# A change to a kernel

A Trainium2 kernel in Tile. Each change is traced through the code before it is run; then its result is given, and at the end why.

## The inputs

From the reference program:

~~~python
D_MODEL = 1024
BATCH = 1
SEQ = 512
DEPTH = 1
CHUNK = 64
EPS = 1e-6
NEG_INF = -1e30
ATT_HEADS = 8
ATT_HEAD_DIM = 64
ATT_WIDTH = ATT_HEADS * ATT_HEAD_DIM
LEFT_CHUNKS = 8
BAND_CHUNKS = LEFT_CHUNKS + 1
BAND = BAND_CHUNKS * CHUNK
REL_MAX = 128
REL_BUCKETS = (CHUNK - 1) + REL_MAX + 1
SSM_WIDTH = D_MODEL - ATT_WIDTH
SSM_GROUP = 16
SSM_GROUPS = SSM_WIDTH // SSM_GROUP
SSM_STATE = 64
MIX_WIDTH = ATT_WIDTH + SSM_WIDTH
IN_WIDTH = 3 * ATT_WIDTH + SSM_WIDTH
MEM_LEN = 256
MEM_HEADS = 4
MEM_HEAD_DIM = D_MODEL // MEM_HEADS
PEER_HEADS = 8
PEER_KEYS = 128
PEER_EXPERTS = PEER_KEYS * PEER_KEYS
PEER_TOPK = 16
PEER_QDIM = 256
PEER_BLOCK = 128
kernel_name = 'hybrid_chunkattn_s5_peer_block'
~~~

The reference program's inputs, by name, type and shape:

~~~text
x: float32 [1, 512, 1024]
mem: float32 [1, 256, 1024]
norm_mix_g: float32 [1, 1024]
w_in: float32 [1, 1024, 2048]
att_q_g: float32 [1, 64]
att_k_g: float32 [1, 64]
rel_bias: float32 [1, 8, 192]
ssm_lam_re: float32 [1, 32, 64]
ssm_lam_im: float32 [1, 32, 64]
ssm_log_step: float32 [1, 32]
ssm_b_re: float32 [1, 32, 64, 16]
ssm_b_im: float32 [1, 32, 64, 16]
ssm_c_re: float32 [1, 32, 16, 64]
ssm_c_im: float32 [1, 32, 16, 64]
ssm_d: float32 [1, 32, 16]
ssm_w_glu: float32 [1, 512, 512]
ssm_b_glu: float32 [1, 512]
att_out_g: float32 [1, 512]
ssm_out_g: float32 [1, 512]
w_out: float32 [1, 1024, 1024]
norm_mem_g: float32 [1, 1024]
norm_memkv_g: float32 [1, 1024]
w_mem_q: float32 [1, 1024, 1024]
w_mem_k: float32 [1, 1024, 1024]
w_mem_v: float32 [1, 1024, 1024]
mem_q_g: float32 [1, 256]
mem_k_g: float32 [1, 256]
w_mem_o: float32 [1, 1024, 1024]
norm_peer_g: float32 [1, 1024]
w_peer_q: float32 [1, 1024, 2048]
peer_keys: float32 [1, 8, 2, 128, 128]
peer_u: float32 [1, 16384, 1024]
peer_v: float32 [1, 16384, 1024]
~~~

## The kernel

This version passes the check below. Parts that the changes do not touch are left out, as marked.

~~~python
from contextlib import ExitStack
import numpy as np
import concourse.bass as bass
import concourse.tile as tile
from concourse import mybir
from concourse.masks import make_identity
F32 = mybir.dt.float32
F32R = mybir.dt.float32r
BF16 = mybir.dt.bfloat16
FP16 = mybir.dt.float16
I32 = mybir.dt.int32
U32 = mybir.dt.uint32
AF = mybir.ActivationFunctionType
OP = mybir.AluOpType
AX = mybir.AxisListType
PSUM = bass.MemoryType.PSUM
DRAM = bass.MemoryType.DRAM
EPS = 1e-6
NEG = -1e30
NEG_BIG = -3.0e38
TWO_PI = 6.283185307179586
C1 = 6.28125
C2 = 0.0019350051879882812
C3 = TWO_PI - C1 - C2
MAGIC = 12582912.0
VEC = {}
_o = 0
for _n, _w in (("gatt", 4), ("gssm", 4), ("bglu", 4), ("gmq", 2), ("gmk", 2), ("gaq", 1), ("gak", 1),
               ("lstep", 16), ("lre", 16), ("lim", 16)):
    VEC[_n] = (_o, _w)
    _o += _w
NVEC = _o
NB8 = 10
PLAN = 'im012kK34g5v6V7'
POG = 0
LK = "v"
LV = "gv"
LO = "gv"
LM = "g"
LG = "v"
LQ = "g"
NSB = 3
NPT = 3
QT = 'ggaaagga'
NT_ = "s"
OT = "ss"
BANKS = {"g": 2, "s": 2, "a": 4}
class Ctx:
    pass
def setup(tc, es):
    c = Ctx()
    c.alt = 0
    c.nc = nc = tc.nc
    c.V, c.S, c.G, c.P = nc.vector, nc.scalar, nc.gpsimd, nc.tensor
    pool = lambda n, **k: es.enter_context(tc.tile_pool(name=n, **k))
    c.cp, c.ps, c.wp, c.tp, c.dr = (pool("cp", bufs=1), pool("ps", bufs=1, space=PSUM), pool("wp", bufs=1),
                                    pool("tmp", bufs=2), pool("dr", bufs=1, space=DRAM))
    V, S, G, P = c.V, c.S, c.G, c.P
    c.ident = c.cp.tile([128, 128], F32, name="ident")
    make_identity(nc, c.ident)
    c.eps = c.cp.tile([128, 1], F32, name="eps")
    G.memset(c.eps, EPS)
    c.ones = c.cp.tile([128, 2], F32, name="ones")
    G.memset(c.ones, 1.0)
    c.mhalf = c.cp.tile([128, 4], F32, name="mhalf")
    G.memset(c.mhalf, -0.5)
    c.X0 = c.cp.tile([128, 1024], F32, name="X0")
    c.h2 = c.dr.tile([4, 128, 1024], F32, name="h2")
    def pst(tag, name):
        return c.ps.tile([128, 512], F32, tag="ps" + tag, name=name, bufs=BANKS[tag])
    def t2(name, w=512, dt=F32):
        return c.tp.tile([128, w], dt, tag="t2", name=name, bufs=6)
    def t4(name, dt=F32, w=1024):
        return c.tp.tile([128, w], dt, tag="t4", name=name, bufs=4)
    def small(name, shape, dt=F32, bufs=4):
        return c.tp.tile(shape, dt, tag=name, name=name, bufs=bufs)
    def p8(shape, name, dt):
        return c.cp.tile(shape, dt, tag="p8", name=name, bufs=4)
    def vc(name, i=None):
        o, w = VEC[name]
        return c.vec[:, o:o + w] if i is None else c.vec[:, o + i:o + i + 1]
    def load_split(src, leng=None):
        if isinstance(leng, str):
            c.alt += 1
            leng = None if leng[c.alt % len(leng)] == "v" else G
        sh = list(src.shape)
        raw = c.wp.tile(sh, F32, tag="wraw", name="wraw", bufs=3)
        nc.sync.dma_start(raw, src)
        hi = c.wp.tile(sh, F32R, tag="whi", name="whi", bufs=4)
        lo = c.wp.tile(sh, F32R, tag="wlo", name="wlo", bufs=4)
        S.activation(hi, raw, AF.Copy)
        leng = leng or V
        ins = leng.tensor_tensor(lo, raw, hi, op=OP.subtract).ins
        if leng is G:
            c.lo_ins = ins
        c.split_ins = ins
        return hi, lo
    def rpow(dst, src, scale):
        n = src.shape[1]
        v = small("rv", [128, 4])
        V.tensor_scalar(v[:, :n], src, scale, EPS, op0=OP.mult, op1=OP.add)
        G.tensor_tensor(dst, v[:, :n], c.mhalf[:, :n], op=OP.pow)
    def mm3(out, lhs, rhs, first, last):
        P.matmul(out, lhs[0], rhs[0], start=first, stop=False)
        P.matmul(out, lhs[0], rhs[1], start=False, stop=False)
        P.matmul(out, lhs[1], rhs[0], start=False, stop=last)
    def gemmT(out, src, XT, leng=None):
        w = load_split(src, leng)
        for k in range(8):
            mm3(out, [t[:, k] for t in w], [t(k) for t in XT], k == 0, k == 7)
    def gemmT2(outs, srcs, XT, halves, leng=None):
        ws = [load_split(s, leng) for s in srcs]
        for h in halves:
            t_ = slice(h * 256, h * 256 + 256)
            for out, w in zip(outs, ws):
                for k in range(8):
                    mm3(out[:, t_], [t[:, k] for t in w], [t(k)[:, t_] for t in XT], k == 0, k == 7)
    def gemmN(srcs, XT, blocks, evac, k0=0, leng=None):
        ws = [[load_split(s, leng or G) for s in col] for col in srcs]
        for b in blocks:
            for ct, col in enumerate(ws):
                pv = pst("g", "pv")
                nk = 2 * len(col)
                for k in range(nk):
                    mm3(pv, [t(k0 + k)[:, b * 128:(b + 1) * 128] for t in XT], [t[:, k % 2] for t in col[k // 2]],
                        k == 0, k == nk - 1)
                evac(b, ct, pv)
    def gemmK(srcs, XT, blocks, evac, tag="g", leng=None):
        pvs = [pst(tag, "pv") for _ in blocks]
        for i, s in enumerate(srcs):
            w = load_split(s, leng or G)
            for b, pv in zip(blocks, pvs):
                for k in range(2):
                    mm3(pv, [t(2 * i + k)[:, b * 128:(b + 1) * 128] for t in XT], [t[:, k] for t in w],
                        i == 0 and k == 0, i == len(srcs) - 1 and k == 1)
        for b, pv in zip(blocks, pvs):
            evac(b, 0, pv)
    def norm_T(src, blocks, gain, hl, keep=None, gb=None):
        if gb is None:
            gb = t4("gb")
            nc.sync.dma_start(gb, gain.partition_broadcast(128))
        for b in blocks:
            xn = t4("xn")
            ss = small("nss", [128, 2])
            S.activation(xn, src(b), AF.Square, accum_out=ss[:, 0:1])
            rpow(ss[:, 1:2], ss[:, 0:1], 1.0 / 1024)
            V.scalar_tensor_tensor(xn, src(b), ss[:, 1:2], gb, op0=OP.mult, op1=OP.mult)
            if keep:
                keep(b, xn)
            for half in range(2):
                pt = pst("s", "ntp")
                for q in range(4):
                    k = half * 4 + q
                    P.transpose(pt[:, q * 128:(q + 1) * 128], xn[:, k * 128:(k + 1) * 128], c.ident)
                pt3 = pt.rearrange("p (k t) -> p k t", k=4)
                hi, lo = hl[0].part(half, b), hl[1].part(half, b)
                S.activation(hi, pt3, AF.Copy)
                c.nt_ins = V.tensor_tensor(lo, pt3, hi, op=OP.subtract).ins
    for f in (pst, t2, t4, small, p8, vc, load_split, rpow, mm3, gemmT, gemmT2, gemmN, gemmK, norm_T):
        setattr(c, f.__name__, f)
    return c
class Rows:
    def __init__(self, make, name, w=512):
        self.make, self.name, self.w, self.n, self.tl = make, name, w, 2048 // w, {}
    def tile(self, i):
        if i not in self.tl:
            self.tl[i] = self.make([128, self.n, self.w], f"{self.name}{i}", F32R)
        return self.tl[i]
    def __call__(self, k):
        return self.tile(k // self.n)[:, k % self.n]
    def part(self, half, b):
        k = half * 4
        return self.tile(k // self.n)[:, k % self.n:k % self.n + 4, b * 128:(b + 1) * 128]
def pair(make, name, w=512):
    return Rows(make, name + "h", w), Rows(make, name + "l", w)
def front(tc, I, c):
    nc, V, S, G, P, cp, tp = c.nc, c.V, c.S, c.G, c.P, c.cp, c.tp
    pst, t2, t4, small, vc, rpow, mm3, gemmT, gemmN, norm_T = (
        c.pst, c.t2, c.t4, c.small, c.vc, c.rpow, c.mm3, c.gemmT, c.gemmN, c.norm_T)
    ident, ones, load_split = c.ident, c.ones, c.load_split
    with tc.tile_pool(name="f1", bufs=1) as f1:
        def b8(shape, name, dt=F32):
            return f1.tile(shape, dt, tag="b8", name=name, bufs=NB8)
        def fx(name, shape, dt=F32):
            return f1.tile(shape, dt, name=name)
        c.vec = fx("vec", [128, NVEC])
        xr = I["x"].rearrange("(b p) d -> b p d", p=128)
        def load_x(h, gb=None):
            for b in range(4):
                nc.sync.dma_start(h[b // 2][:, b % 2], xr[b])
                if b == 0 and gb is not None:
                    nc.sync.dma_start(gb, I["gmix"].partition_broadcast(128))
            return lambda b: h[b // 2][:, b % 2]
        gb = b8([128, 1024], "gb")
        h = [b8([128, 2, 1024], f"h{i}") for i in range(2)]
        x = load_x(h, gb)
        tab = b8([128, 8, 256], "tab")
        s5 = tab[:, 0:4].rearrange("p a (g c) -> p a g c", g=16)
        Bb = tab[:, 4:6].rearrange("p a (g c) -> p a g c", g=16)
        nci = tab[:, 6].rearrange("p (g c) -> p g c", g=16)
        AR = tab[:, 7, 0:128].rearrange("p (a g j) -> p a g j", a=2, g=16)
        XT = pair(c.p8, "XT")
        norm_T(x, range(4), None, XT, gb=gb)
        Us = c.dr.tile([4, 512, 128], F32, name="Us")
        Ug = b8([128, 16, 128], "Ug")
        pus = [pst("g", "pu") for _ in range(2)]
        c.gemmT2(pus, [I["w_u"][m] for m in range(2)], XT, (0, 1), G)
        nc.sync.dma_start(c.vec, I["vec"])
        nc.sync.dma_start(tab[:, 0:4], I["s5"])
        dsk = fx("dsk", [32, 16])
        nc.sync.dma_start(dsk, I["ssm_d"])
        for m in range(4):
            if m < 2:
                pu = pus[m]
            else:
                pu = pst("g", "pu")
                gemmT(pu, I["w_u"][m], XT, V)
            uT = t2("uT").rearrange("p (j c) -> p j c", j=4)
            S.activation(uT, pu.rearrange("p (c j) -> p j c", j=4), AF.Copy)
            nc.sync.dma_start(Us[:, m * 128:(m + 1) * 128, :].rearrange("j p c -> p j c"), uT)
        for a in range(2):
            for j in range(4):
                nc.scalar.dma_start(Ug[64 * a + 16 * j:64 * a + 16 * j + 16],
                                    Us[j].rearrange("(g a ch) c -> a ch g c", a=2, ch=16)[a])
        AP_r, AP_i = fx("AP_r", [128, 16, 5]), fx("AP_i", [128, 16, 5])
        fr, fi, rho_r, rho_i, mag4 = [fx(n, [128, 16]) for n in ("fr", "fi", "rho_r", "rho_i", "mag4")]
        sc = [fx(f"sc{i}", [128, 16]) for i in range(8)]
        T = G.tensor_tensor
        def cmul(T, or_, oi, ar, ai, br, bi, t0, t1):
            T(t0, ar, br, op=OP.mult)
            T(t1, ai, bi, op=OP.mult)
            T(or_, t0, t1, op=OP.subtract)
            T(t0, ar, bi, op=OP.mult)
            T(t1, ai, br, op=OP.mult)
            T(oi, t0, t1, op=OP.add)
        step, th, mg, n_, r_, den = sc[0], sc[1], sc[2], sc[3], sc[4], sc[5]
        lr, li = vc("lre"), vc("lim")
        S.activation(step, vc("lstep"), AF.Exp)
        V.tensor_tensor(th, li, step, op=OP.mult)
        V.tensor_tensor(mg, lr, step, op=OP.mult)
        S.activation(mg, mg, AF.Exp)
        for off, dst in ((0.0, rho_i), (0.25, rho_r)):
            V.tensor_scalar(n_, th, 1.0 / TWO_PI, off, op0=OP.mult, op1=OP.add)
            V.tensor_scalar(n_, n_, MAGIC, None, op0=OP.add)
            V.tensor_scalar(n_, n_, MAGIC, None, op0=OP.subtract)
            V.scalar_tensor_tensor(r_, n_, -C1, th, op0=OP.mult, op1=OP.add)
            V.scalar_tensor_tensor(r_, n_, -C2, r_, op0=OP.mult, op1=OP.add)
            V.scalar_tensor_tensor(r_, n_, -C3, r_, op0=OP.mult, op1=OP.add)
            if off:
                V.tensor_scalar(r_, r_, TWO_PI / 4, None, op0=OP.add)
# ... lines 251 to 255 left out
        V.tensor_tensor(a_r, mg, rho_r, op=OP.mult)
        V.tensor_tensor(a_i, mg, rho_i, op=OP.mult)
        zr = n_
        V.tensor_scalar(zr, a_r, 1.0, None, op0=OP.subtract)
        V.tensor_tensor(den, lr, lr, op=OP.mult)
        V.tensor_tensor(r_, li, li, op=OP.mult)
        V.tensor_tensor(den, den, r_, op=OP.add)
        V.reciprocal(den, den)
        t0, t1 = sc[6], sc[7]
        V.tensor_tensor(t0, zr, lr, op=OP.mult)
        V.tensor_tensor(t1, a_i, li, op=OP.mult)
        V.tensor_tensor(t0, t0, t1, op=OP.add)
        V.tensor_tensor(fr, t0, den, op=OP.mult)
        V.tensor_tensor(t0, a_i, lr, op=OP.mult)
        V.tensor_tensor(t1, zr, li, op=OP.mult)
        V.tensor_tensor(t0, t0, t1, op=OP.subtract)
        V.tensor_tensor(fi, t0, den, op=OP.mult)
        sm0, sm1 = [tab[:, 7, o:o + 64].rearrange("p (g j) -> p g j", g=16) for o in (128, 192)]
# ... lines 274 to 279 left out
        V.tensor_tensor(mag4, mg, mg, op=OP.mult)
        V.tensor_tensor(mag4, mag4, mag4, op=OP.mult)
# ... lines 282 to 284 left out
        BB = c.X0.rearrange("p (a g c) -> p a g c", a=2, g=16)
# ... lines 286 to 291 left out
        def diag(T, dst, x, y, op):
            for a in range(2):
                r = slice(64 * a, 64 * a + 64)
                G.memset(dst[r, :, 64 * (1 - a):64 * (1 - a) + 64], 0.0)
                T(dst[r, :, r].rearrange("p g (j c) -> p g j c", j=4), x[r], y[r], op=op)
        def w4(n, g=16):
            return t4(n)[:, :g * 64].rearrange("p (g j c) -> p g j c", g=g, j=4)
# ... lines 299 to 301 left out
        V.tensor_tensor(w0, cr, pr, op=OP.mult)
        V.tensor_tensor(w1, ci, pi, op=OP.mult)
        diag(V.tensor_tensor, CAr, w0, w1, OP.add)
        w0, w1 = w4("w0"), w4("w1")
        V.tensor_tensor(w0, cr, pi, op=OP.mult)
        V.tensor_tensor(w1, ci, pr, op=OP.mult)
# ... lines 308 to 315 left out
        def square_unit():
            V.tensor_tensor(s0, r4[:, 0], r4[:, 0], op=OP.mult)
            V.tensor_tensor(s1, r4[:, 1], r4[:, 1], op=OP.mult)
            V.tensor_tensor(nr, r4[:, 0], r4[:, 1], op=OP.mult)
            V.tensor_tensor(r4[:, 0], s0, s1, op=OP.subtract)
            V.tensor_scalar(r4[:, 1], nr, 2.0, None, op0=OP.mult)
            V.tensor_tensor(s0, r4[:, 0], r4[:, 0], op=OP.mult)
            V.tensor_tensor(s1, r4[:, 1], r4[:, 1], op=OP.mult)
            V.tensor_tensor(s0, s0, s1, op=OP.add)
            V.tensor_scalar(s0, s0, -0.5, 1.5, op0=OP.mult, op1=OP.add)
            V.tensor_tensor(r4[:, 0], r4[:, 0], s0, op=OP.mult)
            V.tensor_tensor(r4[:, 1], r4[:, 1], s0, op=OP.mult)
        for _ in range(2):
            square_unit()
        Tr, Ti = b8([128, 16, 128], "Tr"), b8([128, 16, 128], "Ti")
        V.memset(Tr[:, :, 0:1], 1.0)
        V.memset(Ti[:, :, 0:1], 0.0)
        n = 1
        while n < 128:
            tt0, tt1 = [t4(n__)[:, :16 * n].rearrange("p (g c) -> p g c", g=16) for n__ in ("tt0", "tt1")]
            sh = [128, 16, n]
            cmul(V.tensor_tensor, Tr[:, :, n:2 * n], Ti[:, :, n:2 * n], Tr[:, :, 0:n], Ti[:, :, 0:n],
# ... lines 338 to 341 left out
        def make_Mn(hf):
            s_ = slice(hf * 8, hf * 8 + 8)
            T = V.tensor_tensor if hf == 0 else G.tensor_tensor
            sh = [128, 8, 4, 16]
            w2 = lambda n: t2(n).rearrange("p (g j c) -> p g j c", g=8, j=4)
            m_ = [t4(f"Mn{hf}").rearrange("p (g n) -> p g n", g=8) for _ in range(2)]
            br, bi = [Bb[:, h, s_].unsqueeze(2).broadcast_to(sh) for h in range(2)]
            ar, ai = [AR[:, h, s_].unsqueeze(3).broadcast_to(sh) for h in range(2)]
            w0, w1 = w2("w0"), w2("w1")
            T(w0, br, ar, op=OP.mult)
            T(w1, bi, ai, op=OP.mult)
            diag(T, m_[0], w0, w1, OP.subtract)
            w0, w1 = w2("w0"), w2("w1")
            T(w0, br, ai, op=OP.mult)
            T(w1, bi, ar, op=OP.mult)
            diag(T, m_[1], w0, w1, OP.add)
            return m_
        Mn = make_Mn(0)
        id2 = fx("id2", [32, 2, 16])
        nc.sync.dma_start(id2, I["id2"])
        Kc = b8([32, 16, 128], "Kc")
        Mx = b8([128, 16, 128], "Mx")
        def local():
            G.memset(Mx, 0.0)
            dd = t4("dd")[:32, :512].rearrange("p (g a c) -> p g a c", g=16, a=2)
            shd = [32, 16, 2, 16]
            G.tensor_tensor(dd, id2.unsqueeze(1).broadcast_to(shd),
                            dsk.unsqueeze(2).unsqueeze(3).broadcast_to(shd), op=OP.mult)
            for q in range(4):
                pt = pst("a", "kps")
                for z in range(4):
                    o = pt[:32, z * 128:(z + 1) * 128]
                    P.matmul(o, BB[:, 0, q * 4 + z], CAr[:, q * 4 + z], start=True, stop=False)
                    P.matmul(o, BB[:, 1, q * 4 + z], CAi[:, q * 4 + z], start=False, stop=True)
                S.activation(Kc[:, q * 4:q * 4 + 4].rearrange("p a b -> p (a b)"), pt[:32, :], AF.Copy)
            k0 = Kc.rearrange("p g (a j c) -> p g a j c", a=2, j=4)[:, :, :, 0]
            V.tensor_tensor(k0, k0, dd, op=OP.add)
            for a in range(2):
                for j in range(4):
                    r = 64 * a + 16 * j
                    (nc.sync if j % 2 else nc.scalar).dma_start(
                        Mx[r:r + 16, :, r:64 * a + 64], Kc[16 * a:16 * a + 16, :, 64 * a:64 * a + 64 - 16 * j])
        def min_T(hf, Mn):
            m_ = [t4("MT").rearrange("p (g n) -> p g n", g=8) for _ in range(2)]
            for h in range(2):
                for q in range(2):
                    pt = pst("a", "mtp")
                    for z in range(4):
                        P.transpose(pt[:, z * 128:(z + 1) * 128],
                                    Mn[h][:, q * 4 + z], ident)
                    S.activation(m_[h][:, q * 4:q * 4 + 4].rearrange("p a b -> p (a b)"), pt, AF.Copy)
            return m_
        XX = []
        def a2(name):
            return f1.tile([128, 512], F32, tag="asb", name=name, bufs=NSB)
        def p2(name):
            return f1.tile([128, 512], F32, tag="apt", name=name, bufs=NPT)
        def scan(q, MT):
            pb = [pst("s", "pb") for _ in range(2)]
            s_ = slice(q * 4, q * 4 + 4)
            v3 = lambda a: a.rearrange("p (g c) -> p g c", g=4)
            for h in range(2):
                for z in range(4):
                    P.matmul(pb[h][:, z * 128:(z + 1) * 128], MT[h][:, q % 2 * 4 + z], Ug[:, q * 4 + z], start=True, stop=True)
            X = t4("XX").rearrange("p (h g c) -> p h g c", h=2, g=4)
            XX.append(X)
            G.memset(X[:, :, :, 0:1], 0.0)
            br, bi = v3(pb[0]), v3(pb[1])
            tr, ti = Tr[:, s_], Ti[:, s_]
            x0, x1, zr_, zi_ = [v3(f(n_)) for n_, f in (("x0", p2), ("x1", p2), ("zr", a2), ("zi", a2))]
            V.tensor_tensor(x0, br, tr, op=OP.mult)
            V.tensor_tensor(x1, bi, ti, op=OP.mult)
            V.tensor_tensor(zr_, x0, x1, op=OP.add)
            V.tensor_tensor(x0, bi, tr, op=OP.mult)
            V.tensor_tensor(x1, br, ti, op=OP.mult)
            V.tensor_tensor(zi_, x0, x1, op=OP.subtract)
            for z in (zr_, zi_):
                for g in range(4):
                    V.tensor_tensor_scan(z[:, g], mag4[:, q * 4 + g:q * 4 + g + 1].broadcast_to([128, 128]), z[:, g], 0.0,
                                         op0=OP.mult, op1=OP.add)
            n_ = slice(0, 127)
            T = V.tensor_tensor
            T(x0, zr_, tr, op=OP.mult)
            T(x1, zi_, ti, op=OP.mult)
            T(X[:, 0, :, 1:128], x0[:, :, n_], x1[:, :, n_], op=OP.subtract)
            T(x0, zr_, ti, op=OP.mult)
            T(x1, zi_, tr, op=OP.mult)
            T(X[:, 1, :, 1:128], x0[:, :, n_], x1[:, :, n_], op=OP.add)
        def readout(q):
            py = pst("s", "py")
            for z in range(4):
                g = q * 4 + z
                X = XX[q]
                o = py[:, z * 128:(z + 1) * 128]
                P.matmul(o, Mx[:, g], Ug[:, g], start=True, stop=False)
                P.matmul(o, CAr[:, g], X[:, 0, z], start=False, stop=False)
                P.matmul(o, CAi[:, g], X[:, 1, z], start=False, stop=True)
            S.activation(Ug[:, q * 4:q * 4 + 4].rearrange("p g c -> p (g c)"), py, AF.Copy)
        yT = []
        def relay():
            Ys = c.dr.tile([32, 16, 4, 128], F32, name="Ys")
            for a in range(2):
                for j in range(4):
                    (nc.sync if j % 2 else nc.scalar).dma_start(
                        Ys.rearrange("(g a) ch j c -> a j ch g c", a=2)[a, j], Ug[64 * a + 16 * j:64 * a + 16 * j + 16])
            yT.append(b8([128, 4, 512], "yT"))
            nc.scalar.dma_start(yT[0], Ys.rearrange("(m g) ch j c -> (g ch) m (j c)", m=4))
        qk = [b8([128, 4, 512], n_) for n_ in ("qT", "kT")]
        gq8 = fx("gq8", [128, 1])
        V.tensor_scalar(gq8, vc("gaq", 0), 0.125, None, op0=OP.mult)
        ind = fx("ind", [128, 4, 8])
        nc.sync.dma_start(ind, I["ind"])
        sel, selr = t2("sel")[:8], f1.tile([8, 512], F32R, tag="bt", name="selr", bufs=2)
        nc.sync.dma_start(sel, I["sel"])
        V.tensor_copy(selr, sel)
        pns = []
        for i in range(2):
            pn = pst("a", "pn")
            for m in range(4):
                pq = pst("g", "pq")
                gemmT(pq, I["w_qk"][i * 4 + m], XT, V)
                sq = t2("sq")
                S.activation(sq, pq, AF.Square)
                S.activation(qk[i][:, m], pq, AF.Copy, scale=vc("gak", 0) if i else gq8)
                P.matmul(pn[:8], ind[:, m], sq, start=m == 0, stop=m == 3)
            pns.append(pn)
            if i == 0:
                local()
                MT = min_T(0, Mn)
                scan(0, MT)
            else:
                scan(1, MT)
                Mn = make_Mn(1)
                readout(0)
                readout(1)
                MT = min_T(1, Mn)
                scan(2, MT)
        rhl = []
        for pn in pns:
            vr, rs, nw = [t2(n_)[:8] for n_ in ("vr", "rs", "nw")]
            V.tensor_scalar(vr, pn[:8], 1.0 / 64, EPS, op0=OP.mult, op1=OP.add)
            S.activation(rs, vr, AF.Ln)
            S.activation(rs, rs, AF.Exp, scale=-0.5)
            V.tensor_tensor(nw, rs, rs, op=OP.mult)
            V.tensor_tensor(nw, nw, vr, op=OP.mult)
            V.tensor_scalar(nw, nw, -0.5, 1.5, op0=OP.mult, op1=OP.add)
            V.tensor_tensor(rs, rs, nw, op=OP.mult)
            rh, rl = t2("rh", 512, F32R)[:8], t2("rl", 512, F32R)[:8]
            V.tensor_copy(rh, rs)
            V.tensor_tensor(rl, rs, rh, op=OP.subtract)
            rhl.append((rh, rl))
        vN = b8([128, 4, 512], "vN")
        gemmN([[I["w_v"][i] for i in range(4)]], XT, range(4), lambda b, ct, p: S.activation(vN[:, b], p, AF.Copy), leng=V)
        scan(3, MT)
        readout(2)
        readout(3)
        relay()
        for i, (rh, rl) in enumerate(rhl):
            for m in range(4):
                pbc = pst("a", "pbc")
                P.matmul(pbc, selr[:, m * 128:(m + 1) * 128], rh, start=True, stop=False)
                P.matmul(pbc, selr[:, m * 128:(m + 1) * 128], rl, start=False, stop=True)
                V.tensor_tensor(qk[i][:, m], qk[i][:, m], pbc, op=OP.mult)
        M = []
        def mem_in():
            M.extend(pair(c.p8, "M", 256))
            me = c.p8([128, 2, 1024], "me", F32)
            nc.scalar.dma_start(me, I["mem"].rearrange("(b p) d -> p b d", p=128))
            norm_T(lambda b: me[:, b], range(2), I["gkv"], M)
        mkv = {}
        def mem_k(ct):
            if ct == 0:
                mkv["kN"] = b8([128, 2, 1024], "kN")
                mkv["ks"] = small("ks", [128, 2, 4], bufs=1)
            kN, ks = mkv["kN"], mkv["ks"]
            def ev(b, _, p):
                S.activation(kN[:, b, ct * 512:(ct + 1) * 512], p, AF.Copy)
                for e in range(2):
                    S.activation(t2("kj")[:, :256], p[:, e * 256:(e + 1) * 256], AF.Square,
                                 accum_out=ks[:, b, ct * 2 + e:ct * 2 + e + 1])
            c.gemmK([I["w_mk"][ct * 4 + i] for i in range(4)], M, range(2), ev, leng=LK)
            if ct == 0:
                return
            mkT = mkv["k"] = b8([128, 8, 256], "mkT")
            dg = []
            for b in range(2):
                rk = small("rk", [128, 4])
                rpow(rk, ks[:, b], 1.0 / 256)
                d_ = t2("dg").rearrange("p (h t) -> p h t", h=4)
                V.tensor_tensor(d_, ident.unsqueeze(1).broadcast_to([128, 4, 128]),
                                rk.unsqueeze(2).broadcast_to([128, 4, 128]), op=OP.mult)
                dg.append(d_)
            for hd in range(4):
                pk = pst("g", "pk")
                for m in range(2):
                    for b in range(2):
                        P.matmul(pk[:, m * 256 + b * 128:m * 256 + (b + 1) * 128], kN[:, b, hd * 256 + m * 128:hd * 256 + (m + 1) * 128],
                                 dg[b][:, hd], start=True, stop=True)
                for m in range(2):
                    S.activation(mkT[:, hd * 2 + m], pk[:, m * 256:(m + 1) * 256], AF.Copy, scale=vc("gmk", m))
        def mem_v(ct):
            if ct == 0:
                mkv["v"] = b8([128, 2, 1024], "mv")
            c.gemmK([I["w_mv"][ct * 4 + i] for i in range(4)], M, range(2),
                  lambda b, _, p: S.activation(mkv["v"][:, b, ct * 512:(ct + 1) * 512], p, AF.Copy), leng=LV)
        mix = pair(c.p8, "mix")
        rst = fx("rst", [128, 2, 4])
        def glu_in():
            yT.extend(b8([128, 4, 512], n, F32R) for n in ("yh", "yl"))
            S.activation(yT[0], yT[0], AF.Gelu)
            for m in range(4):
                S.activation(yT[1][:, m], yT[0][:, m], AF.Copy)
                V.tensor_tensor(yT[2][:, m], yT[0][:, m], yT[1][:, m], op=OP.subtract)
        def glu():
            yh, yl = yT[1:]
            sqs = t2("sqs")
            sg = [v.rearrange("p (m t) -> p m t", m=2) for v in (c.X0, t4("sg"))]
            for m in range(4):
                pz = pst("g", "pz")
                wg = load_split(I["w_glu"][m], LG)
                for k in range(4):
                    mm3(pz, [t[:, k] for t in wg], [yh[:, k], yl[:, k]], k == 0, k == 3)
                V.tensor_scalar(sg[m // 2][:, m % 2], pz, vc("bglu", m), None, op0=OP.add)
            for s_ in sg:
                S.activation(s_, s_, AF.Sigmoid)
            for m in range(4):
                ssm = t2("ssm")
                V.tensor_tensor(ssm.rearrange("p (c j) -> p j c", j=4), sg[m // 2][:, m % 2].rearrange("p (j c) -> p j c", j=4),
                                yT[0][:, m].rearrange("p (j c) -> p j c", j=4), op=OP.mult)
                sq = t2("sq2") if m else sqs
                S.activation(sq, ssm, AF.Square)
                if m:
                    G.tensor_tensor(sqs, sqs, sq, op=OP.add)
                S.activation(mix[0](4 + m), ssm, AF.Copy, scale=vc("gssm", m))
                V.scalar_tensor_tensor(mix[1](4 + m), ssm, vc("gssm", m), mix[0](4 + m), op0=OP.mult, op1=OP.subtract)
            pss = pst("s", "pss")
            for b in range(4):
                P.matmul(pss[:, b * 2:b * 2 + 2], sqs[:, b * 128:(b + 1) * 128], ones[:, 0:2], start=True, stop=True)
            rpow(rst[:, 1], pss[:, 0:8].rearrange("p (b t) -> p b t", t=2)[:, :, 0], 1.0 / 512)
        att = b8([128, 4, 512], "att")
        def att_head(h):
            qT, kT = qk
            r_ = slice((h % 2) * 64, (h % 2) * 64 + 64)
            bt = f1.tile([128, 512], F32, tag="bt", name="bt", bufs=2)
            nc.sync.dma_start(bt, I["bt"][h])
            G.memset(bt[0:64, 448:512], NEG)
            po = pst("g" if h < POG else "s", "po")
            sm = small("asm", [128, 2, 4])
            for grp in ((3,), (2,), (0, 1)):
                pS = pst("a", "pS")
                sb = a2("asb")
                pt = p2("apt")
                o = 0
                for b in grp:
                    n = 128 * (b + 1)
                    P.matmul(pS[:, o:o + n], qT[r_, h // 2, b * 128:(b + 1) * 128], kT[r_, h // 2, :n], start=True, stop=True)
                    V.tensor_tensor_reduce(sb[:, o:o + n], pS[:, o:o + n], bt[:, 512 - n:512], -1.0, -NEG_BIG, OP.add, OP.min, sm[:, 0, b:b + 1])
                    c.exp_ins = S.activation(sb[:, o:o + n], sb[:, o:o + n], AF.Exp, bias=sm[:, 0, b:b + 1], scale=-1.0, accum_out=sm[:, 1, b:b + 1]).ins
                    o += n
                for kb in range(o // 128):
                    P.transpose(pS[:, kb * 128:(kb + 1) * 128], sb[:, kb * 128:(kb + 1) * 128], ident)
                V.tensor_copy(pt[:, :o], pS[:, :o])
                o = 0
                for b in grp:
                    for kb in range(b + 1):
                        P.matmul(po[:, b * 64:(b + 1) * 64], pt[:, o:o + 128], vN[:, kb, h * 64:(h + 1) * 64],
                                 start=kb == 0, stop=kb == b)
                        o += 128
            V.reciprocal(sm[:, 1], sm[:, 1])
            V.tensor_tensor(att[:, :, h * 64:(h + 1) * 64], po[:, :256].rearrange("p (b d) -> p b d", b=4),
                            sm[:, 1].unsqueeze(2).broadcast_to([128, 4, 64]), op=OP.mult)
        todo = {"m": mem_in, "i": glu_in, "g": glu, "k": lambda: mem_k(0), "K": lambda: mem_k(1), "v": lambda: mem_v(0), "V": lambda: mem_v(1)}
        for o in PLAN:
            att_head(int(o)) if o.isdigit() else todo[o]()
        sums = small("sums", [128, 4])
        for b in range(4):
            junk = t2("aj")
            S.activation(junk, att[:, b], AF.Square, accum_out=sums[:, b:b + 1])
            pT = pst("s", "paT")
            for k in range(4):
                P.transpose(pT[:, k * 128:(k + 1) * 128], att[:, b, k * 128:(k + 1) * 128], ident)
            for k in range(4):
                s_ = pT[:, k * 128:(k + 1) * 128]
                d_ = slice(b * 128, (b + 1) * 128)
                S.activation(mix[0](k)[:, d_], s_, AF.Copy, scale=vc("gatt", k))
                V.scalar_tensor_tensor(mix[1](k)[:, d_], s_, vc("gatt", k), mix[0](k)[:, d_], op0=OP.mult, op1=OP.subtract)
        rpow(rst[:, 0], sums, 1.0 / 512)
        x = load_x([b8([128, 2, 1024], f"h{i}") for i in range(2)])
        for part in (1, 0):
            def add(b, ct, p):
                o = x(b)[:, ct * 512:(ct + 1) * 512]
                V.scalar_tensor_tensor(o, p, rst[:, part, b:b + 1], o, op0=OP.mult, op1=OP.add)
            gemmN([[I["w_out"][ct * 4 + part * 2 + i] for i in range(2)] for ct in range(2)], mix, range(4), add, k0=part * 4, leng=LO)
        H = pair(c.p8, "H")
        norm_T(x, range(4), I["gmem"], H)
        mkT, mv = mkv["k"], mkv["v"]
        O = pair(b8, "O")
        def mem_head(hd):
            mq = t4("mq").rearrange("p (m t) -> p m t", m=2)
            pn = pst(NT_, "pmn")
            pqs = [pst(QT[hd * 2 + m], "pmq") for m in range(2)]
            if hd == 0:
                c.gemmT2(pqs, [I["w_mq"][m] for m in range(2)], H, (0, 1), LQ)
            sqs = [t2("sqm") for _ in range(2)]
            for m in range(2):
                pq = pqs[m]
                if hd:
                    gemmT(pq, I["w_mq"][hd * 2 + m], H, LQ)
                S.activation(sqs[m], pq, AF.Square)
                V.tensor_scalar(mq[:, m], pq, vc("gmq", m), None, op0=OP.mult)
            sq = sqs[0]
            V.tensor_tensor(sq, sq, sqs[1], op=OP.add)
            for b in range(4):
                P.matmul(pn[:, b * 2:b * 2 + 2], sq[:, b * 128:(b + 1) * 128], ones[:, 0:2], start=True, stop=True)
            rq = small("rq", [128, 4])
            rpow(rq, pn[:, 0:8].rearrange("p (b t) -> p b t", t=2)[:, :, 0], 1.0 / 256)
            V.tensor_scalar(rq, rq, 0.0625, None, op0=OP.mult)
            yield
            pTs = t4("pTs").rearrange("p (m t) -> p m t", m=2)
            pTp = [pst("a", "pmT") for _ in range(2)]
            sm = small("msm", [128, 2, 4])
            for b in range(4):
# ... lines 664 to 668 left out
                V.scalar_tensor_tensor(mx, mx, -1.0, rq[:, b:b + 1], op0=OP.mult, op1=OP.mult)
                pe = t2("mpe")[:, :256]
                S.activation(pe, pS[:, :256], AF.Exp, bias=mx, scale=rq[:, b:b + 1], accum_out=se)
                V.reciprocal(se, se)
                V.tensor_scalar(pe, pe, se, None, op0=OP.mult)
# ... lines 674 to 677 left out
            for m in range(2):
                po = pst(OT[m], "pmo")
                for kb in range(2):
                    P.matmul(po, mv[:, kb, hd * 256 + m * 128:hd * 256 + (m + 1) * 128], pTs[:, kb], start=kb == 0, stop=kb == 1)
                S.activation(O[0](hd * 2 + m), po, AF.Copy)
                V.tensor_tensor(O[1](hd * 2 + m), po, O[0](hd * 2 + m), op=OP.subtract)
        hs = [mem_head(hd) for hd in range(4)]
        next(hs[0])
# ... lines 686 to 691 left out
        for part in range(2):
            def add(b, ct, p):
                o = x(b)[:, ct * 512:(ct + 1) * 512]
                V.tensor_tensor(o, p, o, op=OP.add)
            gemmN([[I["w_mo"][ct * 4 + part * 2 + i] for i in range(2)] for ct in range(2)], O, order, add, k0=part * 4, leng=LM)
        def keep0(b, xn):
            nc.scalar.dma_start(c.h2[b], x(b))
            if b == 0:
                V.tensor_copy(c.X0, xn)
        c.PT = pair(c.p8, "PT")
        norm_T(x, order, I["gpeer"], c.PT, keep0)
NT = 384
LEAD = 28
NSPILL = 8
FREE = 12
HOLD = 10
IOH = 2
ULV = (8,)
KS = 2
H0 = 2
SLACK = 4
WTP = 1
LATE = (6, 18, 30)
PREP = (1, 3)
GSC = 32768.0
ROWS = ((0, 1, 16), (1, 1, 8), (2, 2, 5), (4, 4, 3), (8, 8, 1))
NC_ = sum(n * w for _, n, w in ROWS)
IOX = bass.IndirectOffsetOnAxis
def peer(tc, I, c, out):
    nc, V, S, G, P = c.nc, c.V, c.S, c.G, c.P
    pst, t2, t4, mm3, ident, load_split, h2 = c.pst, c.t2, c.t4, c.mm3, c.ident, c.load_split, c.h2
    PTh, PTl = c.PT
    with tc.tile_pool(name="pp", bufs=1) as pp, tc.tile_pool(name="tq", bufs=2) as tq:
        def s8(shape, name):
            return pp.tile(shape, F32, tag="s8", name=name, bufs=4)
        def act_tile(name):
            return pp.tile([128, NT], F32, tag="act", name=name, bufs=LEAD + 3)
        keys = s8([128, 16, 128], "keys")
        nc.scalar.dma_start(keys, I["keys"])
        iob = pp.tile([128, NC_, 16], BF16, name="iob")
        ioz = pp.tile([128, 128, 2], FP16, name="ioz")
        def iota(t, n, w):
            with tc.issue_after(c.lo_ins):
                G.iota(t, pattern=[[1, n], [0, w]], base=0, channel_multiplier=0, allow_small_or_imprecise_dtypes=True)
        ORDER = (1, 2, 3, 0)
        top, ex = [pp.tile([128, 4, 8, 16], F32, name=n) for n in ("top", "ex")]
        gt = top
        gs = pp.tile([128, 4, 8], F32, name="gs")
        ei = pp.tile([128, 128], I32, name="ei")
        late = {}
        S0 = c.dr.tile([6, 128, NT], F32, name="S0")
# ... lines 743 to 768 left out
        def topk(h, scs, g):
            nb, b0 = len(scs[0]), (0, 2, 3)[g]
            tv = tq.tile([128, 2, nb, 16], F32, tag="tv", name="tv")
            ti = tq.tile([128, 2, nb, 16], U32, tag="ti", name="ti")
# ... lines 773 to 780 left out
            tf = tq.tile([128, 2, nb, 16], F32, tag="tf", name="tf")
            S.activation(tf[:, 0], ti[:, 0], AF.Copy, scale=128.0)
            S.activation(tf[:, 1], ti[:, 1], AF.Copy)
            ca = tq.tile([128, nb, NC_], F32, tag="ca", name="ca")
            cx = tq.tile([128, nb, NC_], F32, tag="cx", name="cx")
# ... lines 786 to 794 left out
            pi = tq.tile([128, nb, 16], U32, tag="pi", name="pi")
            pf = tq.tile([128, nb, 16], BF16, tag="pf", name="pf")
# ... lines 797 to 804 left out
            for b in range(nb):
                sh = [128, NC_, 16]
                eq = tq.tile(sh, BF16, tag="eq", name="eq")
                ev = pp.tile([128, 16, NC_], F32, tag="ev", name="ev", bufs=1)
# ... lines 809 to 811 left out
        def gates(g):
            r = ((0, 2), (2, 3), (3, 4))[g]
            r = slice(*r)
            gt_, gs_ = gt[:, r], gs[:, r]
            V.tensor_copy(gs_, gt_[:, :, :, 0])
            V.tensor_tensor(gt_, gt_, gs_.unsqueeze(3).broadcast_to(gt_.shape), op=OP.subtract)
            S.activation(gt_, gt_, AF.Exp)
            V.tensor_reduce(gs_, gt_, axis=AX.X, op=OP.add)
            V.reciprocal(gs_, gs_)
            V.tensor_tensor(gt_, gt_, gs_.unsqueeze(3).broadcast_to(gt_.shape), op=OP.mult)
            if g == 2:
                V.tensor_copy(ei, ex[:, 3].rearrange("p h k -> p (h k)"))
        def topk_late(h, g):
            if g == 2:
                for hs in (h * 2, h * 2 + 1):
                    if hs % 3 == 0:
                        late[1] = act_tile("sc0")
                        n = min(16 - hs, 3) * 128
                        nc.sync.dma_start(late[1][:, :n], S0[hs // 3, :, :n])
                    late[h, hs % 2, 1] = late[1][:, hs % 3 * 128:hs % 3 * 128 + 128]
            topk(h, [[late[h, s, g - 1]] for s in range(2)], g)
# ... lines 833 to 842 left out
        dots = pp.tile([128, 128], F32, name="dots")
# ... lines 844 to 861 left out
        Wd = c.dr.tile([32, 128, 12, 4, 32], F32, name="Wd")
        prepared = {}
        def prepare(b):
# ... lines 865 to 874 left out
            iT = tq.tile([128, 64, 2, 2], FP16, tag="iT", name="iT")
            V.tensor_copy(iT.rearrange("p q a z -> p a q z"), pt[:, 0:256].rearrange("p (a q z) -> p a q z", a=2, z=2))
            gp = [tq.tile([128, 128], FP16, tag=f"gp{i}", name=f"gp{i}") for i in range(2)]
# ... lines 878 to 880 left out
        def build_w():
            for b in range(3):
                sh = [128, 4, 128, 2]
                for sb in range(4):
# ... lines 885 to 888 left out
                    for q in range(4):
                        AE = t4("oAE", FP16, 2048).rearrange("p (x i z) -> p x i z", x=8, z=2)
                        AE4 = AE.rearrange("p (q a) i z -> p q a i z", a=2)
                        A, E = AE4[:, :, 1], AE4[:, :, 0]
                        B = [t2(n, 1024, FP16).rearrange("p (q i z) -> p q i z", q=4, z=2) for n in ("oB0", "oB1")]
# ... lines 894 to 916 left out
        UORDER = [*range(128 - NSPILL, 128), *range(128 - NSPILL)]
        Ad = c.dr.tile([NSPILL, 128, NT], F32, name="Ad")
# ... lines 919 to 933 left out
        def u_phase(n):
            for _ in u_steps(n):
                pass
        acc = []
        def load_wt(i):
            wts[i] = wt = s8([128, 12, 128], "wt")
            nc.scalar.dma_start(wt, Wd[i].rearrange("i s c t -> i s (c t)"))
# ... lines 941 to 1017 left out
    def c(a):
        return np.ascontiguousarray(a)
    def wT(w):
        k = w.shape[0] // 128
        return c(w.reshape(k, 128, w.shape[1] // 128, 128).transpose(2, 1, 0, 3))
    def wN(w):
        return c(w.reshape(w.shape[0] // 256, 2, 128, w.shape[1] // 512, 512).transpose(3, 0, 2, 1, 4)
                 .reshape(-1, 128, 2, 512))
    def col(v):
        return v.reshape(-1, 128).T
# ... lines 1028 to 1037 left out
    ct = lambda v: b5(v.transpose(0, 2, 1))
# ... lines 1039 to 1041 left out
    bt = i["rel_bias"][0][:, bucket]
    ind = (np.arange(8)[None, None, :] == 2 * np.arange(4)[None, :, None] + np.arange(128)[:, None, None] // 64).astype(np.float32)
# ... lines 1044 to 1056 left out
def body(tc, I, out):
    I["pv"] = I["peer_v"].rearrange("(c i) d -> c i d", c=128)
    with ExitStack() as es:
        c = setup(tc, es)
        front(tc, I, c)
        peer(tc, I, c, out)
def kernel(**inputs):
# ... lines 1064 to 1066 left out
    arrays, I = {}, {}
    for name, a in lay(inputs).items():
        arrays[f"in_{name}_dram"] = a
        I[name] = nc.dram_tensor(f"in_{name}_dram", a.shape, mybir.dt.from_np(a.dtype), kind="ExternalInput").ap()
    out = nc.dram_tensor("out_0_dram", (512, 1024), F32, kind="ExternalOutput").ap()
# ... lines 1072 to 1076 left out
~~~

## The check

Each version is built for the chip and then run in the instruction-level simulator with its race detector on. The run must end, and the outputs must be finite and agree with the reference within bounds. A version can fail by a data race, a semaphore race, a deadlock, NaN or inf, wrong values, a read of memory that it has not written, or a refusal by the build. The simulator fills memory that was never written with NaN and refuses most reads of bytes that still belong to an earlier tile. Tile gives a tile its slot at its first write; tiles of one tag take their slots in the order in which the code first writes them, while other ready work may be reordered; a deadlock over slots is found when the kernel is built.

## Change 1, to the kernel above

~~~diff
--- before.py
+++ after.py
@@ -31,7 +31,7 @@
     _o += _w
 NVEC = _o
 NB8 = 10
-PLAN = 'im012kK34g5v6V7'
+PLAN = 'i012K34g5v6V7'
 POG = 0
 LK = "v"
 LV = "gv"
@@ -446,72 +446,16 @@
                         Ys.rearrange("(g a) ch j c -> a j ch g c", a=2)[a, j], Ug[64 * a + 16 * j:64 * a + 16 * j + 16])
             yT.append(b8([128, 4, 512], "yT"))
             nc.scalar.dma_start(yT[0], Ys.rearrange("(m g) ch j c -> (g ch) m (j c)", m=4))
-        qk = [b8([128, 4, 512], n_) for n_ in ("qT", "kT")]
-        gq8 = fx("gq8", [128, 1])
-        V.tensor_scalar(gq8, vc("gaq", 0), 0.125, None, op0=OP.mult)
-        ind = fx("ind", [128, 4, 8])
-        nc.sync.dma_start(ind, I["ind"])
-        sel, selr = t2("sel")[:8], f1.tile([8, 512], F32R, tag="bt", name="selr", bufs=2)
-        nc.sync.dma_start(sel, I["sel"])
-        V.tensor_copy(selr, sel)
-        pns = []
-        for i in range(2):
-            pn = pst("a", "pn")
-            for m in range(4):
-                pq = pst("g", "pq")
-                gemmT(pq, I["w_qk"][i * 4 + m], XT, V)
-                sq = t2("sq")
-                S.activation(sq, pq, AF.Square)
-                S.activation(qk[i][:, m], pq, AF.Copy, scale=vc("gak", 0) if i else gq8)
-                P.matmul(pn[:8], ind[:, m], sq, start=m == 0, stop=m == 3)
-            pns.append(pn)
-            if i == 0:
-                local()
-                MT = min_T(0, Mn)
-                scan(0, MT)
-            else:
-                scan(1, MT)
-                Mn = make_Mn(1)
-                readout(0)
-                readout(1)
-                MT = min_T(1, Mn)
-                scan(2, MT)
-        rhl = []
-        for pn in pns:
-            vr, rs, nw = [t2(n_)[:8] for n_ in ("vr", "rs", "nw")]
-            V.tensor_scalar(vr, pn[:8], 1.0 / 64, EPS, op0=OP.mult, op1=OP.add)
-            S.activation(rs, vr, AF.Ln)
-            S.activation(rs, rs, AF.Exp, scale=-0.5)
-            V.tensor_tensor(nw, rs, rs, op=OP.mult)
-            V.tensor_tensor(nw, nw, vr, op=OP.mult)
-            V.tensor_scalar(nw, nw, -0.5, 1.5, op0=OP.mult, op1=OP.add)
-            V.tensor_tensor(rs, rs, nw, op=OP.mult)
-            rh, rl = t2("rh", 512, F32R)[:8], t2("rl", 512, F32R)[:8]
-            V.tensor_copy(rh, rs)
-            V.tensor_tensor(rl, rs, rh, op=OP.subtract)
-            rhl.append((rh, rl))
-        vN = b8([128, 4, 512], "vN")
-        gemmN([[I["w_v"][i] for i in range(4)]], XT, range(4), lambda b, ct, p: S.activation(vN[:, b], p, AF.Copy), leng=V)
-        scan(3, MT)
-        readout(2)
-        readout(3)
-        relay()
-        for i, (rh, rl) in enumerate(rhl):
-            for m in range(4):
-                pbc = pst("a", "pbc")
-                P.matmul(pbc, selr[:, m * 128:(m + 1) * 128], rh, start=True, stop=False)
-                P.matmul(pbc, selr[:, m * 128:(m + 1) * 128], rl, start=False, stop=True)
-                V.tensor_tensor(qk[i][:, m], qk[i][:, m], pbc, op=OP.mult)
         M = []
         def mem_in():
-            M.extend(pair(c.p8, "M", 256))
-            me = c.p8([128, 2, 1024], "me", F32)
+            M.extend(pair(b8, "M", 256))
+            me = b8([128, 2, 1024], "me")
             nc.scalar.dma_start(me, I["mem"].rearrange("(b p) d -> p b d", p=128))
             norm_T(lambda b: me[:, b], range(2), I["gkv"], M)
         mkv = {}
         def mem_k(ct):
             if ct == 0:
-                mkv["kN"] = b8([128, 2, 1024], "kN")
+                mkv["kN"] = c.p8([128, 2, 1024], "kN", F32)
                 mkv["ks"] = small("ks", [128, 2, 4], bufs=1)
             kN, ks = mkv["kN"], mkv["ks"]
             def ev(b, _, p):
@@ -544,6 +488,64 @@
                 mkv["v"] = b8([128, 2, 1024], "mv")
             c.gemmK([I["w_mv"][ct * 4 + i] for i in range(4)], M, range(2),
                   lambda b, _, p: S.activation(mkv["v"][:, b, ct * 512:(ct + 1) * 512], p, AF.Copy), leng=LV)
+        qk = [b8([128, 4, 512], n_) for n_ in ("qT", "kT")]
+        gq8 = fx("gq8", [128, 1])
+        V.tensor_scalar(gq8, vc("gaq", 0), 0.125, None, op0=OP.mult)
+        ind = fx("ind", [128, 4, 8])
+        nc.sync.dma_start(ind, I["ind"])
+        sel, selr = t2("sel")[:8], f1.tile([8, 512], F32R, tag="bt", name="selr", bufs=2)
+        nc.sync.dma_start(sel, I["sel"])
+        V.tensor_copy(selr, sel)
+        pns = []
+        for i in range(2):
+            pn = pst("a", "pn")
+            for m in range(4):
+                pq = pst("g", "pq")
+                gemmT(pq, I["w_qk"][i * 4 + m], XT, V)
+                sq = t2("sq")
+                S.activation(sq, pq, AF.Square)
+                S.activation(qk[i][:, m], pq, AF.Copy, scale=vc("gak", 0) if i else gq8)
+                P.matmul(pn[:8], ind[:, m], sq, start=m == 0, stop=m == 3)
+            pns.append(pn)
+            if i == 0:
+                local()
+                MT = min_T(0, Mn)
+                scan(0, MT)
+            else:
+                scan(1, MT)
+                Mn = make_Mn(1)
+                readout(0)
+                readout(1)
+                MT = min_T(1, Mn)
+                scan(2, MT)
+        rhl = []
+        mem_in()
+        for pn in pns:
+            vr, rs, nw = [t2(n_)[:8] for n_ in ("vr", "rs", "nw")]
+            V.tensor_scalar(vr, pn[:8], 1.0 / 64, EPS, op0=OP.mult, op1=OP.add)
+            S.activation(rs, vr, AF.Ln)
+            S.activation(rs, rs, AF.Exp, scale=-0.5)
+            V.tensor_tensor(nw, rs, rs, op=OP.mult)
+            V.tensor_tensor(nw, nw, vr, op=OP.mult)
+            V.tensor_scalar(nw, nw, -0.5, 1.5, op0=OP.mult, op1=OP.add)
+            V.tensor_tensor(rs, rs, nw, op=OP.mult)
+            rh, rl = t2("rh", 512, F32R)[:8], t2("rl", 512, F32R)[:8]
+            V.tensor_copy(rh, rs)
+            V.tensor_tensor(rl, rs, rh, op=OP.subtract)
+            rhl.append((rh, rl))
+        vN = b8([128, 4, 512], "vN")
+        gemmN([[I["w_v"][i] for i in range(4)]], XT, range(4), lambda b, ct, p: S.activation(vN[:, b], p, AF.Copy), leng=V)
+        mem_k(0)
+        scan(3, MT)
+        readout(2)
+        readout(3)
+        relay()
+        for i, (rh, rl) in enumerate(rhl):
+            for m in range(4):
+                pbc = pst("a", "pbc")
+                P.matmul(pbc, selr[:, m * 128:(m + 1) * 128], rh, start=True, stop=False)
+                P.matmul(pbc, selr[:, m * 128:(m + 1) * 128], rl, start=False, stop=True)
+                V.tensor_tensor(qk[i][:, m], qk[i][:, m], pbc, op=OP.mult)
         mix = pair(c.p8, "mix")
         rst = fx("rst", [128, 2, 4])
         def glu_in():
~~~

### Trace

1. Hunks in order.
 - PLAN drops `m` and `k`: 'i012K34g5v6V7'.
 - `mem_in`: M's two tiles and `me` move from tag p8 (4 slots) to b8 (NB8 = 10).
 - `mem_k(0)`: `kN` moves from b8 to p8.
 - The qk/scan/readout/relay code moves below the mem definitions. `mem_in()` is called after the qk loop, before the `rhl` loop, and `mem_k(0)` after the w_v `gemmN`, before `scan(3, MT)`.

2. Names and shapes. `Rows` calls `make(shape, name, F32R)`, and `b8(shape, name, dt)` accepts that. With w=256, n=8, so M is one [128,8,256] tile per half, 8 KiB, the b8 size. `me` and `kN` are [128,2,1024] F32, also 8 KiB. `c.p8` is set by `setattr`. `mem_k`, `M` and `mkv` are defined before their calls. These close.

3. p8: XT holds all four slots (two tiles high, two low). Its last reader is the w_v `gemmN`, and kN's first write comes after that in the code, so a slot frees. `mix` later needs four. `glu` first writes two of them, and the other two come after the heads. kN's last read is in `K`, which PLAN puts before `g`. p8 closes.

4. t2 has 6 slots. After the `rhl` loop rh and rl twice hold four, and `ev` in `mem_k(0)` uses "kj" one at a time, so two remain. PSUM "a": two `pn` banks are held across `mem_in`, which takes none of that tag. `gemmK` takes two "g" banks, which is what BANKS gives. These close.

5. b8 in the head stage, at `K`: qT, kT, vN, yT, yh, yl, Mh, Ml, att, mkT = 10. That just fits. After `g` yT, yh and yl go, so mv fits.

6. b8 at the new `mem_in()`. Which tiles still have readers to come? Ug, Tr and Ti serve `scan(3, MT)`. Ug, Mx, CAr and CAi serve `readout(2)` and `readout(3)`. qT and kT serve the pbc multiply and the heads.

7. Are CAr and CAi in b8? Their allocation is in left-out lines. Each is indexed as [128,16,128] F32, 8 KiB. Printed per-partition pools: b8 80, p8 32, t4 16, t2 12, wraw 12, whi 16, wlo 16, X0 4, asb 6, apt 6, bt 4: 204 KiB before small tiles. Two separate 8 KiB tiles would make 220, while the Trainium skill's SBUF page leaves about 208 KiB usable. p8 is full with XT, and a t4 slot is 4 KiB. So they occupy b8. The passing loop agrees: tab, Ug, CAr, CAi, Tr, Ti, qT, Mx, Kc, kT = 10 = NB8.

8. By `mem_in()` Kc's readers (the Mx DMAs and `k0` add) are behind, and tab's last printed reader is `make_Mn(1)`. Eight remain: Ug, CAr, CAi, Tr, Ti, Mx, qT, kT. Two slots are free. First writes in code order: the DMA into `me` takes slot 9, `S.activation(hi, pt3, AF.Copy)` for Mh takes slot 10, and `V.tensor_tensor(lo, pt3, hi, ...)` needs an eleventh for Ml.

9. Could `me` free itself? It is read by `src(b)` for b = 0 and 1, but Mh lives on for `K`, `v` and `V`. For `me` to go, `xn` of block 1 must be made. Both reads of `src(1)` (Square and scalar_tensor_tensor) write xn, a t4 tile, and need no Ml. So is `me` releasable before Ml is written?
 t4 has 4 slots. MT's two tiles stay live for `scan(3, MT)`, and XX[2] is live until `readout(2)`. That leaves one slot. `gb` of `norm_T` takes it, and `xn` of block 0 then has none until something frees. XX[0] and XX[1] are already read out.

10. That corrects step 8's route: t4 stops even sooner. MT (2) + XX[2] + gb = 4, so `xn`, first written by the Square activation, waits. gb is read by the scalar_tensor_tensor that also needs xn, so gb cannot go first.

11. Can `scan(3)` or `readout(2)` run ahead and free something? `scan(3)` writes `X = t4("XX")`, which comes after xn in tag t4's order. `readout(2)` takes `py` from PSUM "s", after norm_T's `ntp` and scan(3)'s `pb` in that tag's order. `ntp` needs xn, so `py` waits too. MT cannot go before scan(3)'s matmuls, whose `pb` also follows `ntp`. The cycle: xn waits for a t4 slot; its holders MT, XX[2], gb wait for scan(3), readout(2) and xn.

12. No data order is at fault: Tile's dependencies order the moved reads, and no unwritten name appears. The first failure is the certain slot cycle on t4 at `norm_T` inside the new `mem_in()`, with b8 also at its limit there. The build should find that no slot can be given: a deadlock, on any schedule.

Verdict before the run: it deadlocks (chance of passing: 4 in 100).

### Result

The version deadlocked.

~~~text
DeadlockException: Deadlock detected!
Tile whi_1420 (needed by I-1422, InstActivation from kernel.py::91) is waiting for a slot of tag 'whi' (without tag= or offset=, a tile's tag is its name) of pool 'wp' (bufs=4); all of that tag's slots are held by whi_1288, whi_1294, whi_1300, whi_1306.
Tile wraw_1472 (needed by I-1473, InstDMACopy from kernel.py::88) is waiting for a slot of tag 'wraw' (without tag= or offset=, a tile's tag is its name) of pool 'wp' (bufs=3); all of that tag's slots are held by wraw_1418, wraw_1436, wraw_1454.
Tile xn_1213 (needed by I-1215, InstActivation from kernel.py::145) is waiting for a slot of tag 't4' of pool 'tmp' (bufs=4); all of that tag's slots are held by MT_1147, MT_1148, XX_1183, gb_1211.
Tile pv_1362 (needed by I-1363, InstMatmult from kernel.py::104) is waiting for a slot of tag 'psg' of pool 'ps' (bufs=2); all of that tag's slots are held by pv_1310, pv_1336.
Tile bt_1722 (needed by I-1723, InstDMACopy from kernel.py::588) is waiting for a slot of tag 'bt' (without tag= or offset=, a tile's tag is its name) of pool 'f1' (bufs=2); all of that tag's slots are held by bt_1620, bt_1671.
Tile pS_1691 (needed by I-1694, InstMatmult from kernel.py::599) is waiting for a slot of tag 'psa' of pool 'ps' (bufs=4); all of that tag's slots are held by pS_1625, pS_1640, pS_1653, pS_1676.
If the tiles on a line above must be live at the same time, raise bufs= for their tag or give some of them another tag.
  line 1074, in kernel: with tile.TileContext(nc, schedule_with_timeline_sim=True) as tc:
~~~

## Trying a fix

Steps 10 and 11 found it: `xn_1213` waits for t4 while `MT_1147`, `MT_1148`, `XX_1183` and `gb_1211` hold its four slots. The repair must put `scan(3, MT)`, MT's last reader, before `mem_in()`, which frees two slots and takes one.

~~~diff
--- before.py
+++ after.py
@@ -520,4 +520,5 @@
                 scan(2, MT)
         rhl = []
+        scan(3, MT)
         mem_in()
         for pn in pns:
@@ -537,5 +538,4 @@
         gemmN([[I["w_v"][i] for i in range(4)]], XT, range(4), lambda b, ct, p: S.activation(vN[:, b], p, AF.Copy), leng=V)
         mem_k(0)
-        scan(3, MT)
         readout(2)
         readout(3)
~~~

After scan(3), t4 holds XX[2], XX[3], gb and one xn: exactly four. Block 0's transposes free its xn for block 1. Tr and Ti likely leave b8, so six old tiles plus me, Mh, Ml and vN make ten; me goes before yT. PSUM "s" serves pb, then ntp, then py. The tight t4 count and the unprinted tile allocations are the risk; a second slot cycle looks unlikely. Chance of passing: 85 in 100.

The patched version passed the check.

The run confirms that moving the one call `scan(3, MT)` cures the slot cycle; the patched version was not run on a chip. The early `mem_in()`, `mem_k(0)` and the changed tags stay. The sentence that the repair "must" move this call was too strong: the message itself names a larger `bufs=` or another tag as remedies. Given up is the place of `scan(3, MT)` after the w_v `gemmN`: its first writes now precede those of `norm_T`. The forecast's "six old tiles" in b8 guessed at the left-out allocations of CAr and CAi; a pass does not prove that count.

## Why change 1 failed

The rule that decides the case is the check's: tiles of one tag are first written in code order, so the scheduler cannot free a slot by running the holder's last reader early if that reader needs a tile that comes, in its own tag, after a tile still waiting for that slot or for work behind it. Before the change `mem_in` ran from PLAN, after `scan(3, MT)`, `readout(3)` and `relay()`, when MT and XX were finished. The message's other lines were likely downstream, since the patch touched none of their tags and the build passed.

On a chip. The build stops while the instructions are being ordered, so no program exists and nothing reaches a chip.

The trace in hindsight. The trace's verdict was right. Steps 10 and 11 decided it: the count "MT (2) + XX[2] + gb = 4" holds, and step 11 closes the ways out through the order of PSUM "s". Step 7 rested on left-out lines for CAr and CAi, so step 8's "needs an eleventh" and step 12's `b8` "at its limit" rest on it too. The message has no `b8` line, and Ml's writer was not yet ready. The patched version keeps M and `me` in `b8` and passes, but with `scan(3, MT)` first Tr and Ti can leave, so it does not settle `b8` at the failing place.

To carry over. When a call moves ahead of the last readers of tiles in a shared tag, count the live tiles of that tag at the new place. Then check whether those readers can run first, given the first-write order of every tag they need.
